# A change to a kernel

A Trainium2 kernel in Tile. Each change is traced through the code before it is run; then its result is given, and at the end why.

## The inputs

From the reference program:

~~~python
D_MODEL = 1024
BATCH = 1
SEQ = 2048
DEPTH = 1
DEC_BATCH = 1
DEC_SEQ = 32
PAST_LEN = 2048
CHUNK = 64
W_A = D_MODEL // 4
W_B = D_MODEL // 4
W_C = D_MODEL // 4
W_D = D_MODEL // 4
MIX_WIDTH = W_A + W_B + W_C + W_D
POOL_WINDOWS = (2, 4, 8, 16)
N_POOL = 4
POOL_GW = W_A // N_POOL
POOL_HIST = 15
H_B = 4
DH_B = W_B // H_B
BAND_CHUNKS = 8
ATTN_WINDOW = BAND_CHUNKS * CHUNK
REL_CLIP = 256
H_C = 4
DK_C = W_C // H_C
DV_C = W_C // H_C
CONV_W = 4
QKV_C = 3 * W_C
H_D = 4
DK_D = W_D // (2 * H_D)
DV_D = W_D // H_D
WK_D = H_D * DK_D
GLA_RANK = 16
GLA_GATE_NORM = 16.0
D_FF = 4 * D_MODEL
EPS = 1e-6
NEG_INF = -1e30
PROJ_SIZES = (W_A, 3 * W_B, QKV_C, W_C, H_C, H_C, WK_D, WK_D, W_D, W_D, GLA_RANK)
IN_COLS = W_A + 3 * W_B + QKV_C + W_C + 2 * H_C + 2 * WK_D + 2 * W_D + GLA_RANK
kernel_name = 'hybrid_streaming_encoder_step'
_drawn_inputs = setup_inputs
def setup_inputs(seed: int = 0) -> dict:
    key = jax.random.key(seed)
    ks = jax.random.split(key, 32)
    f32 = jnp.float32
    def nrm(i, shape, scale):
        return scale * jax.random.normal(ks[i], shape, f32)
    l_b = min(ATTN_WINDOW, PAST_LEN)
    dt = jnp.exp(jax.random.uniform(ks[20], (DEPTH, H_C), f32, math.log(1e-3), math.log(1e-1)))
    return {
        'x_prompt': nrm(0, (BATCH, SEQ, D_MODEL), 1.0),
        'x_sample': nrm(1, (DEC_BATCH, DEC_SEQ, D_MODEL), 1.0),
        'cache_pool': nrm(2, (DEPTH, DEC_BATCH, POOL_HIST, W_A), 1.0),
        'cache_attn_k': nrm(3, (DEPTH, DEC_BATCH, H_B, l_b, DH_B), 1.0),
        'cache_attn_v': nrm(4, (DEPTH, DEC_BATCH, H_B, l_b, DH_B), 1.0),
        'state_conv': nrm(5, (DEPTH, DEC_BATCH, CONV_W - 1, QKV_C), 1.0),
        'state_delta': nrm(6, (DEPTH, DEC_BATCH, H_C, DK_C, DV_C), DK_C ** -0.5),
        'state_gla': nrm(7, (DEPTH, DEC_BATCH, H_D, DK_D, DV_D), 1.0),
        'attn_norm_g': 1.0 + nrm(8, (DEPTH, D_MODEL), 0.05),
        'w_in': nrm(9, (DEPTH, D_MODEL, IN_COLS), D_MODEL ** -0.5),
        'pool_w': nrm(10, (DEPTH, N_POOL, POOL_GW, POOL_GW), POOL_GW ** -0.5),
        'pool_scale': 1.0 + nrm(11, (DEPTH, W_A), 0.1),
        'rel_bias': nrm(12, (DEPTH, H_B, 2 * REL_CLIP + 1), 0.5),
        'conv_w': nrm(13, (DEPTH, CONV_W, QKV_C), CONV_W ** -0.5),
        'a_log': jnp.log(jax.random.uniform(ks[14], (DEPTH, H_C), f32, 1.0, 16.0)),
        'dt_bias': dt + jnp.log(-jnp.expm1(-dt)),
        'delta_norm_g': 1.0 + nrm(15, (DEPTH, DV_C), 0.05),
        'gla_w_gk': nrm(16, (DEPTH, GLA_RANK, WK_D), GLA_RANK ** -0.5),
        'gla_b_gk': nrm(17, (DEPTH, WK_D), 0.1),
        'gla_norm_g': 1.0 + nrm(18, (DEPTH, DV_D), 0.05),
        'w_out': nrm(19, (DEPTH, MIX_WIDTH, D_MODEL), MIX_WIDTH ** -0.5),
        'mlp_norm_g': 1.0 + nrm(21, (DEPTH, D_MODEL), 0.05),
        'w_up': nrm(22, (DEPTH, D_MODEL, D_FF), D_MODEL ** -0.5),
        'w_down': nrm(23, (DEPTH, D_FF, D_MODEL), 0.5 * D_FF ** -0.5),
        'final_norm_g': 1.0 + nrm(24, (D_MODEL,), 0.05),
    }
def setup_inputs(seed=0):
    import zlib
    import numpy as np
    out = dict(_drawn_inputs(seed))
    spreads = {}
    factors = {'rel_bias': 3.312,
     'delta_norm_g': 4.427,
     'gla_norm_g': 4.211,
     'pool_scale': 2.687,
     'mlp_norm_g': 3.393}
    for name, (base, spread) in spreads.items():
        noise = np.random.default_rng([zlib.crc32(name.encode()), seed]).standard_normal(out[name].shape)
        drawn = base * np.exp(spread * noise) if base else spread * noise
        out[name] = jnp.asarray(drawn.astype(out[name].dtype))
    for name, factor in factors.items():
        out[name] = (out[name] * factor).astype(out[name].dtype)
    return out
~~~

## The kernel

This version passes the check below. Parts that the changes do not touch are left out, as marked.

~~~python
import math
from contextlib import ExitStack
import numpy as np
import concourse.bass as bass
import concourse.tile as tile
from concourse import mybir
F32 = mybir.dt.float32
F32R = mybir.dt.float32r
BF16 = mybir.dt.bfloat16
U8 = mybir.dt.uint8
AF = mybir.ActivationFunctionType
ALU = mybir.AluOpType
AX = mybir.AxisListType
PSUM = bass.MemoryType.PSUM
DRAM = bass.MemoryType.DRAM
P = 128
D = 1024
SEQ = 2048
NS = 32
NBLK = 4
# ... lines 21 to 31 left out
def _consts():
# ... lines 33 to 50 left out
    put("inv16", 1.0 / np.minimum(win[:, :, None], np.arange(1, 17)[None, None, :]))
    put("chunk", (p[:, None] // 64) == np.arange(2)[None, :])
    put("hm", (p[:, None] // 32) == np.arange(4)[None, :])
    put("par", ((p[:, None] // 32) % 2) == np.arange(2)[None, :])
# ... lines 55 to 60 stand in the diff
        kw = {} if bufs is None else {"bufs": bufs}
        self.t = pool.tile(shape, F32, name=f"{tag}_{k.uid()}", tag=tag, **kw)
        self.done = set()
        self.last = None
    def mm(self, out, r0, m, lhsT, rhs, bank=0):
        qs = {(bank, q) for q in range(r0 // 32, (r0 + m + 31) // 32)}
        have = qs & self.done
        assert not have or have == qs
        self.done |= qs
        return self.order(self.k.nc.tensor.matmul(out, lhsT, rhs, start=not have, stop=True, skip_group_check=True))
    def tr(self, out, src, n):
        return self.order(self.k.nc.tensor.transpose(out, src, self.k.c["ident"][:n, :n]))
    def order(self, ins):
        if self.last is not None:
            self.k.tc.add_manual_dep(
                ins.ins, self.last.ins.name,
                mybir.DependencyInfo(mybir.DependencyClass.NoSync, mybir.DependencyReason.DATA),
                reason="order in a bank")
        self.last = ins
        return ins
def bc(ap, shape):
    return ap.broadcast_to(shape)
class K:
    def __init__(self, tc, a):
        self.tc, self.nc, self.a = tc, tc.nc, a
        self.n = 0
# ... lines 87 to 93 stand in the diff
        return self.n
    def spawn(self, gen, must=True):
        w = next(gen, None)
        if w is not None:
            self.jobs.append([gen, w, must])
    def tick(self):
        for j in list(self.jobs):
            j[1] -= 1
            if j[1] <= 0:
                w = next(j[0], None)
                if w is None:
                    self.jobs.remove(j)
                else:
                    j[1] = w
    def drain(self, all=False):
        while any(j[2] or all for j in self.jobs):
            self.tick()
    def store(self, dst, src, wait=2, key=None):
        self.todo[key] = self.todo.get(key, 0) + 1
        def later():
            yield wait
            self.nc.scalar.dma_start(dst, src)
            self.todo[key] -= 1
        self.spawn(later())
    def ready(self, *keys):
        return all(k in self.done and not self.todo.get(k) for k in keys)
    def setup(self, ctx):
        nc, tc, a = self.nc, self.tc, self.a
        nc.scalar.preload_act_table_set("natural_log_exp_and_others")
        cp = ctx.enter_context(tc.tile_pool(name="cst", bufs=1))
        self.cp = cp
        self.dp = ctx.enter_context(tc.tile_pool(name="dram", bufs=1, space=DRAM))
        self.x2d = self.dp.tile([SEQ + NS, D], F32, name="x2d", tag="x2d")
# ... lines 127 to 139 left out
        self.ld = pool("ld", 4)
# ... lines 141 to 174 left out
    def bias(self):
# ... lines 176 to 190 left out
        for h in range(4):
            src = flat[h, 127:127 + 767 * P].rearrange("(p n) -> p n", n=767)[:, 0:640]
            nc.sync.dma_start(nb[:, h], src)
        nc.gpsimd.memset(nb[0:64, :, 576:640], BIG)
        nc.gpsimd.memset(nb[64:128, :, 0:64], BIG)
        self.done.add("st")
    def rstd(self, x, n):
        nc = self.nc
        j = self.sgt(528).bitcast(BF16)[:, 0:D]
        s = self.nk.tile([P, 1], F32, name="ss", tag="ss", bufs=4)
# ... lines 201 to 204 left out
    def split(self, hi, lo, src, scale=None, eng=None):
        nc = self.nc
        if scale is None:
            nc.scalar.copy(hi, src)
            (eng or nc.vector).tensor_tensor(lo, src, hi.bitcast(F32), ALU.subtract)
        else:
            nc.scalar.activation(hi, src, AF.Copy, scale=scale)
            nc.vector.scalar_tensor_tensor(lo, src, scale, hi.bitcast(F32), ALU.mult, ALU.subtract)
    def wtile(self):
        return self.wt.tile([P, 4 * 280], F32R, name="wt", tag="wt")
    def wdma(self, src, ncols):
        out = []
        for q in range(2):
            raw = self.ld.tile([P, 4 * 280], F32, name="ldt", tag="ld")[:, 0:4 * ncols]
# ... lines 219 to 244 stand in the diff
        w = sum(ns)
        for k2 in range(4):
            ps = PT(self, pool, [P, 512], tag)
# ... lines 248 to 253 left out
            for kk in range(2):
                k = 2 * k2 + kk
                self.split(dst[:, k, 0, o:o + w], dst[:, k, 1, o:o + w], ps.t[:, kk * w:kk * w + w], g[:, k:k + 1])
            yield 0.5 * len(ns)
    def xrows(self, b, u):
        if u == 0:
            xs = [self.ld.tile([P, 4 * 280], F32, name="xt", tag="ld")[:, 0:D] for _ in range(2)]
# ... lines 261 to 263 left out
        for z, x in enumerate(xs):
            self.nc.sync.dma_start(x, self.a["x_prompt_t"][2 * b + u][:, 4 * z:4 * z + 4, :])
        return xs
    def xnorm(self, b, xs, n):
        nc = self.nc
        add = nc.vector
        acc = None
        for x in xs:
            for z in range(0, 4, 2):
                sq = self.sgt()[:, 0:2 * n].rearrange("p (k n) -> p k n", k=2)
                nc.scalar.activation(sq, x[:, z:z + 2], AF.Square)
                if acc is None:
                    acc = sq
                else:
                    add.tensor_tensor(acc, acc, sq, ALU.add)
        f = acc[:, 0]
        add.tensor_tensor(f, f, acc[:, 1], ALU.add)
        yield 4
        ps = self.aux()
        ps.mm(ps.t[:, 0:n], 0, P, self.c["ones"], f)
        nc.scalar.activation(f, ps.t[:, 0:n], AF.Ln, bias=self.eps, scale=1.0 / D)
        nc.scalar.activation(f, f, AF.Exp, scale=-0.5)
        for x in xs:
            if b:
                nc.gpsimd.tensor_tensor(x, x, bc(f.unsqueeze(1), [P, 4, n]), ALU.mult)
            else:
                for z in range(4):
                    nc.vector.tensor_tensor(x[:, z], x[:, z], f, ALU.mult)
    def xsplit(self, xs, o, n):
        hT = self.hT.rearrange("p (k z n) -> p k z n", k=8, z=2)
        for k in range(8):
            self.split(hT[:, k, 0, o:o + n], hT[:, k, 1, o:o + n], xs[k // 4][:, k % 4], self.ag[:, k:k + 1])
    def gemm_fm(self, w, ct, hT, b, odd, halves):
        cs = slice(128 * ct, 128 * ct + 128)
        if b:
            ps = PT(self, self.pg, [P, 512], "g")
            for ts in (slice(0, 256), slice(256, 512)) if halves else (slice(0, 512),):
                for k in range(8):
                    hi, lo = w[k]
# ... lines 303 to 312 stand in the diff
            pt = [(S, S.t[:, 0:256], 0), (S, S.t[:, 512:800], 1)]
        else:
            pt = [(q, q.t[:, 0:w], 0) for w, q in ((256, PT(self, self.pg, [P, 512], "g")), (288, PT(self, self.pg, [P, 512], "g")))]
        for z, (q, t, bank) in enumerate(pt):
            ts = slice(256 * z, 256 + 288 * z)
            for k in range(8):
                hi, lo = w[k]
# ... lines 320 to 327 stand in the diff
        ps = PT(self, self.pg, [P, 512], "g")
        for k in range(8):
            hi, lo = w[k]
# ... lines 331 to 336 stand in the diff
            return self.wk.tile([P, 48], F32, name="sgs", tag="sgs", bufs=8)[:, 0:min(w, 48)]
        return self.wk.tile([P, 528], F32, name="sg", tag="sg", bufs=self.nsg)[:, 0:w]
    def aux(self):
        return PT(self, self.pa, [P, 512], "a")
    def spill_fm(self, seg, b, idx, src, n, key):
# ... lines 342 to 344 left out
        self.store(dst, src.rearrange("p (t w) -> p t w", w=w), key=(key, seg, b))
    def spill_tm(self, seg, t, idx, src, m, key):
        self.store(self.tmd[seg][t, 0:m, idx, :], src, key=(key, seg, t // 4))
    def conv(self, pieces, n, ct, tail, newtail):
        nc = self.nc
        w = self.cw
        acc = self.sgt(n=n)[:, :n]
        hist = tail[:, ct]
        for z, (ps, o, m) in enumerate(pieces):
            nc.vector.tensor_scalar_mul(acc[:, o:o + m], ps[:, :m], w[:, ct, 3:4])
            for j in (2, 1, 0):
                s = 3 - j
                nc.vector.scalar_tensor_tensor(acc[:, o + s:o + m], ps[:, 0:m - s], w[:, ct, j:j + 1], acc[:, o + s:o + m], ALU.mult, ALU.add)
                nc.vector.scalar_tensor_tensor(acc[:, o:o + s], hist[:, 3 - s:3], w[:, ct, j:j + 1], acc[:, o:o + s], ALU.mult, ALU.add)
            hist = newtail[:, ct] if z + 1 == len(pieces) else self.wk.tile([P, 3], F32, name="pt3", tag="pt3", bufs=2)
            nc.vector.tensor_copy(hist, ps[:, m - 3:m])
        e = self.sgt(n=n)[:, :n]
        nc.scalar.activation(e, acc, AF.Exp, scale=-1.0)
        nc.scalar.activation(e, e, AF.Ln, bias=self.one)
        nc.scalar.activation(e, e, AF.Exp, scale=-1.0)
        nc.gpsimd.tensor_tensor(acc, acc, e, ALU.mult)
        return acc
    def l2(self, seg, b, x, ct, n):
        nc = self.nc
        sq = self.sgt(n=n)[:, :n]
        nc.scalar.activation(sq, x, AF.Square)
        yield 4
        ps = self.aux()
        ps.mm(ps.t[:, :n], 0, P, self.c["bones"], sq)
        nc.scalar.activation(sq, ps.t[:, :n], AF.Ln, bias=self.eps)
        nc.scalar.activation(sq, sq, AF.Exp, scale=-0.5)
        nc.vector.scalar_tensor_tensor(x, x, 0.125 if ct < 2 else 1.0, sq, ALU.mult, ALU.mult)
        self.spill_fm(seg, b, 6 + ct, x, n, "c")
    def silu_tm(self, ps, g, m):
        nc = self.nc
        t = self.sgt()
        x, e = t[:m, 0:256], t[:m, 256:512]
        nc.scalar.activation(e, ps, AF.Exp, scale=-1.0)
        nc.vector.tensor_tensor(x.rearrange("p (h d) -> p h d", d=64), ps.rearrange("p (h d) -> p h d", d=64),
                                bc(g[:m].unsqueeze(1), [m, 4, 64]), ALU.mult)
# ... lines 385 to 388 left out
    def stage_in(self, b):
        nc, a = self.nc, self.a
# ... lines 391 to 397 stand in the diff
            raws = self.wdma(src[0], 256)
            self.xnext2 = self.xrows(0, 1)
            xs = self.tl.tile([P, D], F32, name="x0", tag="lc", bufs=1)[:, 0:8 * NS].rearrange("p (k n) -> p k n", k=8)
            xs = [xs[:, 0:4], xs[:, 4:8]]
            for z in range(2):
                nc.sync.dma_start(xs[z], a["x_sample_t"][:, 4 * z:4 * z + 4])
# ... lines 404 to 410 stand in the diff
                next(g)
        ws = {0: self.wnext}
        for seg, n in segs:
            abl[seg] = self.res.tile([P, max(1, n // 128), 24], F32, name="abl", tag=f"abl{seg}")
            tail[seg] = self.res.tile([P, 6, 3], F32, name="tail", tag=f"tail{seg}", bufs=2)
        ptail[0] = self.z3 if b == 0 else self.tail
        if b == 0:
            hist, hc = self.sgt(), (self.sgt(), self.sgt())
            nc.sync.dma_start(hist[0:15, 0:256], a["cache_pool"])
            for z in range(2):
                nc.sync.dma_start(hc[z][0:3, 0:384], a["state_conv"][:, 384 * z:384 * z + 384])
            ptail[1] = self.res.tile([P, 6, 3], F32, name="stail", tag="tail1", bufs=2)
            uh = self.res.tile([P, 2, 16], F32, name="uhs", tag="uh", bufs=2)
            def history():
                yield 1
                ps = self.aux()
                for q in range(2):
                    ps.tr(ps.t[:, 16 * q:16 * q + 15], hist[0:15, 128 * q:128 * q + 128], 15)
# ... lines 429 to 434 left out
        def sink_c(piece):
            def f(seg, n, ct, pieces):
                c6 = 2 * (piece - 3) + ct
                x = self.conv(pieces, n, c6, ptail[seg], tail[seg])
# ... lines 439 to 448 left out
        def sink_u(seg, n, ct, pieces):
            for ps, o, m in pieces:
                nc.scalar.copy(ua[seg][:, ct, 16 + o:16 + o + m], ps[:, :m])
        def sink_fm(idx, scales, key):
            def f(seg, n, ct, pieces):
                x = self.sgt(n=n)[:, :n]
                for ps, o, m in pieces:
                    if scales[ct] is None:
                        nc.vector.tensor_copy(x[:, o:o + m], ps[:, :m])
                    else:
                        nc.scalar.mul(x[:, o:o + m], ps[:, :m], scales[ct])
                self.spill_fm(seg, b, idx + ct, x, n, key)
            return f
        def sink_tm(idx, eng, key):
            def f(seg, i, t, m, ps):
                x = self.sgt()[:m, 0:256]
                (nc.scalar.copy if eng else nc.vector.tensor_copy)(x, ps[:m, 0:256])
                self.spill_tm(seg, t, idx, x, m, key)
            return f
        sinks = {("fm", 3): sink_c(3), ("fm", 4): sink_c(4), ("fm", 5): sink_c(5), ("zab", 0): sink_z,
                 ("tm", 0): sink_tm(0, 1, "a"), ("fm", 1): sink_fm(2, (-0.125, -0.125), "a"), ("fm", 2): sink_fm(4, (None, None), "a"),
                 ("tm", 1): sink_tm(2, 0, "g"), ("tm", 2): sink_g, ("fm", 6): sink_fm(12, (32 ** -0.5, None), "g"), ("fm", 0): sink_u}
        nfm = 0
        last = len(order) - 1
        ends = {m: max(order.index(k) for k in ks) for m, ks in (("z", [("zab", 0)]), ("a", [("tm", 0), ("fm", 1), ("fm", 2)]),
                                                                ("g", [("tm", 1), ("tm", 2), ("fm", 6)]))}
# ... lines 475 to 481 stand in the diff
                    norms = [self.xnorm(b + 1, self.xnext, 256)]
                    self.spawn(norms[0])
                elif z == last:
# ... lines 485 to 491 stand in the diff
                    ua[seg] = self.res.tile([P, 2, 16 + n], F32, name="ua", tag=f"ua{seg}")
                    if seg == 1:
# ... lines 494 to 498 left out
            if key[0] == "fm":
                gs = []
                for ct in range(2):
                    nfm += 1
                    gs.append(self.gemm_fm(w, ct, hT, b, nfm % 2 and ("a", 0, 0) not in self.done, z == 0))
                if z == 0:
                    for g in gs:
                        if b == 0 and g is gs[1]:
                            for n in norms:
# ... lines 508 to 525 stand in the diff
                                    pass
                                self.xsplit((self.xnext, self.xnext2)[i - 2], (0, 256)[i - 2], 256)
            for mark, e in ends.items():
                if z == e:
                    for seg, n in segs:
                        self.done.add((mark, seg, b))
            if key[0] == "zab":
                self.tail = tail[0]
                for seg, n in segs:
                    self.decay(seg, b, abl[seg], n)
                    self.spawn(self.gla_pre(seg, b, abl[seg], n))
                def pre_jobs():
                    while any(self.todo.get(("c", seg, b)) for seg, _ in segs):
                        yield 1
                    yield from self.delta_pre(b)
                self.spawn(pre_jobs())
            if key == ("fm", 0):
                for seg, n in segs:
                    if seg == 0 and b + 1 < NBLK:
                        self.uh = self.res.tile([P, 2, 16], F32, name="uh", tag="uh", bufs=2)
                        nc.vector.tensor_copy(self.uh, ua[0][:, :, n:n + 16])
                    self.spawn(self.pool_mix(seg, b, ua[seg], n, seg == 0 and b == 0), False)
        for seg, n in segs:
            if seg == 1:
                self.spawn(self.rows_out(ua[1], tail[1], n, a["o_pool_s"], a["o_conv_s"]), False)
            elif b == NBLK - 1:
                self.spawn(self.rows_out(ua[0], tail[0], n, a["o_pool_p"], a["o_conv_p"]), False)
    def pool_mix(self, seg, b, ua, n, first):
# ... lines 554 to 556 left out
        for q in range(2):
            u = ua[:, q]
            s2 = self.sgt(w=528, n=n)
            s4 = self.sgt(w=528, n=n)
            g.tensor_tensor(s2[:, 1:L], u[:, 1:L], u[:, 0:L - 1], ALU.add)
            if q == 0:
                g.tensor_tensor(s4[64:, 3:L], s2[64:, 3:L], s2[64:, 1:L - 2], ALU.add)
                g.tensor_copy(s4[:64, 16:L], s2[:64, 16:L])
            else:
                g.tensor_tensor(s4[:, 3:L], s2[:, 3:L], s2[:, 1:L - 2], ALU.add)
                g.tensor_tensor(s2[:, 7:L], s4[:, 7:L], s4[:, 3:L - 4], ALU.add)
                g.tensor_tensor(s4[64:, 16:L], s2[64:, 16:L], s2[64:, 8:L - 8], ALU.add)
# ... lines 569 to 609 left out
        S.done = set()
# ... lines 611 to 624 left out
        return self.wk.tile([P, 256], F32, name="sqo", tag="sqo", bufs=3)
# ... lines 626 to 685 left out
        ps = self.aux()
# ... lines 687 to 692 left out
    def decay(self, seg, b, z, n):
# ... lines 694 to 697 left out
        g, be, e = t[:m, :, 0:4], t[:m, :, 4:8], t[:m, :, 8:12]
# ... lines 699 to 710 left out
    def delta_pre(self, b):
        nc = self.nc
        v, wk, C = nc.vector, self.dk, self.c
# ... lines 714 to 718 left out
        def load(seg, T, t, m, cs, nch):
            c = self.tl.tile([P, 6, P], F32, name="lc", tag="lc", bufs=1, padded_shape=[P, 8, P])
            nc.sync.dma_start(c[:, :, :m], self.fmd[seg][T, :, 6:12, 0:m])
            return c
        def sums(seg, T, t, m, cs, nch):
            g = self.gb[seg][b][0][:, t]
            gt = wk.tile([P, 4, P], F32, name="gt", tag="gt")
            nc.gpsimd.tensor_tensor(gt[:m, :, :m], bc(g.unsqueeze(2), [m, 4, m]), bc(C["triu"][:m, :m].unsqueeze(1), [m, 4, m]), ALU.mult)
            return gt
        nxt = sums(*ent[0])
        c = load(*ent[0])
        yield 1
        for z, (seg, T, t, m, cs, nch) in enumerate(ent):
            chs = [slice(64 * q, 64 * q + cs) for q in range(nch)]
            g, be, egl = (x[:, t] for x in self.gb[seg][b])
# ... lines 734 to 741 left out
            dec = wk.tile([P, 4, 64], F32, name="dec", tag="dec")
            for q, ch in enumerate(chs):
                v.tensor_tensor(dec[ch, :, :cs], pbv[ch, :, 64 * q:64 * q + cs], bc(G[ch].unsqueeze(2), [cs, 4, cs]), ALU.subtract)
            eg = wk.tile([P, 2, P], F32, name="eg", tag="eg")
            for rr in range(2):
                nc.scalar.activation(eg[64 * rr:64 * rr + 64, :, :m], pbv[64 * rr:64 * rr + 64, rr::2, :m], AF.Exp)
            v.scalar_tensor_tensor(dec[:m, :, :cs], dec[:m, :, :cs], 0.0, bc(C["maskT"][:m, :cs].unsqueeze(1), [m, 4, cs]), ALU.min, ALU.add)
            nc.scalar.activation(dec[:m, :, :cs], dec[:m, :, :cs], AF.Exp)
            nc.gpsimd.tensor_copy(egl.rearrange("p (c h) -> p h c", c=2)[:, :, 0:nch], eg[:, :, cs - 1:m:cs])
            db = wk.tile([P, 4, 64], F32, name="db", tag="db")
            nc.gpsimd.tensor_tensor(db[:m, :, :cs], dec[:m, :, :cs], bc(be.unsqueeze(2), [m, 4, cs]), ALU.mult)
            qke = wk.tile([P, 4, P], F32, name="qke", tag="qke")
            nc.gpsimd.tensor_tensor(qke[:, 0:2, :m], c[:, 0:2, :m], eg[:, :, :m], ALU.mult)
            nc.gpsimd.tensor_tensor(qke[:, 2:4, :m], c[:, 2:4, :m], eg[:, :, :m], ALU.mult)
            self.store(self.fmd[seg][T, :, 15:19, 0:m], qke[:, :, :m], key=("d", seg, b))
            if z + 1 < len(ent):
                nxt = sums(*ent[z + 1])
            yield 1
            kvq = wk.tile([P, 3, 4, 64], F32, name="kvq", tag="kvq", padded_shape=[P, 4, 4, 64])
            at = wk.tile([P, 4, 64], F32, name="at", **({"tag": "at", "bufs": 4} if seg == 0 else {"tag": "U"}))
            if cs < 64:
                v.memset(kvq[:m, 2], 0.0)
            for rr in range(2):
# ... lines 765 to 773 left out
                v.tensor_tensor(kvq[:m, 2, rr::2, :cs], pv[:m, 0, :, :cs], dec[:m, rr::2, :cs], ALU.mult)
                v.tensor_tensor(at[:m, rr::2, :cs], pv[:m, 1, :, :cs], db[:m, rr::2, :cs], ALU.mult)
                if rr == 0:
                    v.tensor_tensor(kvq[:m, 0], h4(pq.t[:m, 256:512]), bc(dec[:m, :, cs - 1:cs], [m, 4, 64]), ALU.mult)
                else:
                    nc.scalar.copy(kvq[:m, 1], h4(pq.t[:m, 256:512]))
            self.store(self.tmd[seg][T, 0:m, 4:7, :], kvq[:m].rearrange("p x h j -> p x (h j)"), key=("d", seg, b))
# ... lines 781 to 784 left out
            ats.append(at)
            if z + 1 < len(ent):
                c = load(*ent[z + 1])
# ... lines 788 to 817 left out
        for z, (seg, T, t, m, cs, nch) in enumerate(ent):
            U = wk.tile([P, 4, 64], F32, name="U", tag="U")
# ... lines 820 to 840 left out
        for seg in {e[0] for e in ent}:
            self.done.add(("d", seg, b))
    def load_delta(self, seg, t, n):
# ... lines 844 to 846 left out
        tk = self.tl.tile([P, 5, 4, 64], F32, name="ltk", tag="ltk")
# ... lines 848 to 850 left out
    def delta(self, seg, tiles, nch, cs):
        nxt = self.load_delta(seg, tiles[0], nch * cs)
        yield
        for t in tiles:
            cur = nxt
            if t != tiles[-1]:
                nxt = self.load_delta(seg, t + 1, nch * cs)
            yield from self.delta_tile(seg, t, nch, cs, *cur)
    def delta_tile(self, seg, t, nch, cs, qke, tk):
# ... lines 860 to 862 left out
        v, wk = nc.vector, self.dc
        qe, ke = qke[:, 0:2], qke[:, 2:4]
        kd, vt, qk, U = (tk[:, z] for z in range(4))
        be, egl = (x[:, t % 4] for x in self.gb[seg][t // 4][1:3])
# ... lines 867 to 942 left out
        wk = self.gk
# ... lines 944 to 988 left out
    def gla(self, seg, tiles, nch, cs):
        nc = self.nc
        st = self.sg[seg]
        v, wk, C = nc.vector, self.gk, self.c
# ... lines 993 to 1055 left out
        for seg in range(2):
# ... lines 1057 to 1077 left out
        ps = self.aux()
# ... lines 1079 to 1093 left out
        ps = self.aux()
# ... lines 1095 to 1106 left out
    def out_proj(self, groups):
        nc, a = self.nc, self.a
        free = [self.hT[:, 2048 * z:2048 * z + 2048].rearrange("p (k z n) -> p k z n", k=8, z=2) for z in range(4)]
        queue = [t for g in groups for t in g]
        place = {}
        def load():
# ... lines 1113 to 1115 left out
            m, seg, q, _, _ = self.out_tile(t)
# ... lines 1117 to 1119 left out
            y = self.ld.tile([P, 4 * 280], F32, name="yt", tag="ld")
            yv = y[:, 0:8 * m].rearrange("p (k w) -> p k w", k=8)
            nc.sync.dma_start(yv, self.mixd[seg][q, :, :, 0:m])
            h = free.pop(0) if t < 16 else self.hT[:, 8192:].rearrange("p (k z n) -> p k z n", k=8, z=2)
            self.split(h[:, :, 0, 0:m], h[:, :, 1, 0:m], yv)
            place[t] = h
        def xload(q, t):
            m, seg, _, src, _ = self.out_tile(t)
            xr = self.xr.tile([P, 256], F32, name="xr", tag="xr")
            nc.sync.dma_start(xr[:m], src[:, 256 * q:256 * q + 256])
            return xr
        parts = [(g, q) for z, g in enumerate(groups) for q in (range(4), range(3, -1, -1))[z % 2]]
        units = [(z, t) for z, (g, q) in enumerate(parts) for t in g]
        new = lambda z: not z or parts[z][1] != parts[z - 1][1]
        wn = self.wload(a["w_o"][0], 256)
        for _ in groups[0]:
            load()
        nxt = xload(parts[0][1], units[0][1])
        for n, (z, t) in enumerate(units):
            g, q = parts[z]
            while t not in place:
                load()
                if t not in place:
                    yield 1.3
            if t == g[0] and new(z):
                w = wn
                ahead = next((y for y in range(z + 1, len(parts)) if new(y)), None)
                self.last_part = ahead is None
                wn = None if ahead is None else self.wload(a["w_o"][parts[ahead][1]], 256)
            xr = nxt
            if n + 1 < len(units):
# ... lines 1151 to 1171 stand in the diff
                if not work:
                    continue
                live = True
# ... lines 1175 to 1178 left out
                st[1] += (2.6 if w is None else w) * rate
                while st[1] >= 1.0 and work:
                    st[1] -= 1.0
                    if next(g, g) is g:
                        work.pop(0)
                        if not work or not work[0][0]():
                            break
# ... lines 1186 to 1189 left out
    def phase1(self):
        nc, tc, a = self.nc, self.tc, self.a
        self.right = ExitStack()
        pool = lambda n, b: self.right.enter_context(tc.tile_pool(name=n, bufs=b, side="right"))
        big, self.xr = pool("big", 1), pool("xr", 2)
        hT = big.tile([P, 8 * 2 * 544], F32R, name="hT", tag="hT")
        self.hT = hT
        with ExitStack() as ctx:
            pool = lambda n, b, **kw: ctx.enter_context(tc.tile_pool(name=n, bufs=b, **kw))
# ... lines 1199 to 1210 left out
            self.fmd = [self.dp.tile([nt, P, 19, w], F32, name=f"fmd{q}", tag=f"fmd{q}") for q, (nt, w) in enumerate(((16, P), (1, NS)))]
            self.tmd = [self.dp.tile([nt, w, 8, 256], F32, name=f"tmd{q}", tag=f"tmd{q}") for q, (nt, w) in enumerate(((16, P), (1, NS)))]
            self.mixd = [self.dp.tile([nt, P, 8, w], F32, name=f"mixd{q}", tag=f"mixd{q}") for q, (nt, w) in enumerate(((16, P), (1, NS)))]
# ... lines 1214 to 1217 left out
            def fill():
                for b in range(NBLK):
                    for z, w in enumerate(self.stage_in(b)):
# ... lines 1221 to 1225 left out
                yield from self.out_proj([[0, 1, 2, 3, 16], range(4, 8), range(8, 12), range(12, 15), [15]])
            def sample_delta():
                yield from self.delta(1, [0], 1, 32)
                self.delta_out(1, a["o_delta_s"])
# ... lines 1230 to 1245 stand in the diff
            self.delta_out(0, a["o_delta_p"])
            self.gla_out(0, a["o_gla_p"])
    def mlp_prep(self, blk, hT, pool, tag, psum, ptag, acc=None):
        nc = self.nc
        rows = self.mlp_rows(blk)
        def rows_in(g0):
            xs = []
            for z, (r, m) in list(enumerate(rows))[g0:g0 + 2]:
                x = pool.tile([P, 4 * 280], F32, name="xp", tag=tag)[:, 0:D]
                if acc is None:
                    nc.sync.dma_start(x[:m], self.x2d[r:r + m])
                    src = x
                else:
                    src = acc[z]
                s = self.rstd(src[:m], m)
                if acc is None and z % 2:
                    nc.gpsimd.tensor_scalar(x[:m], src[:m], s[:m], None, ALU.mult)
                else:
                    nc.vector.tensor_scalar(x[:m], src[:m], s[:m], None, ALU.mult)
                xs.append(x)
# ... lines 1266 to 1268 left out
        for g0 in range(0, len(rows), 2):
# ... lines 1270 to 1272 left out
            yield from self.xtrans(xs, [m for _, m in rows[g0:g0 + 2]], hT, 128 * g0, self.mg, psum, ptag)
    def mlp_rows(self, blk):
        return [(1024 * blk + 128 * i, 128) for i in range(8)] + ([(SEQ, NS)] if blk else [])
    def mlp_acc(self, blk, acc):
        for i, (r, m) in enumerate(self.mlp_rows(blk)):
            x = (self.ac if m == 128 else self.ac8).tile([P, D], F32, name="acc", tag=f"acc{i}")
            if m == 128:
                self.nc.sync.dma_start(x[:m], self.x2d[r:r + m])
            acc.append(x)
            yield
    def final(self, x, r, m):
        nc, a = self.nc, self.a
        s = self.rstd(x[:m], m)
        nc.vector.scalar_tensor_tensor(x[:m], x[:m], s[:m], self.fg[:m], ALU.mult, ALU.mult)
        self.store(a["o_y_p"][r:r + m] if r < SEQ else a["o_y_s"], x[:m], 5 if r < SEQ // 2 else 1)
    def phase2(self):
        nc, tc, a = self.nc, self.tc, self.a
        with ExitStack() as ctx:
            pool = lambda n, b, **kw: ctx.enter_context(tc.tile_pool(name=n, bufs=b, **kw))
# ... lines 1292 to 1297 left out
            def weights(src, shape):
                raw = self.ld.tile([P, 4 * 280], F32, name="wur", tag="ld")[:, 0:D]
                hi, lo = wtile(), wtile()
                view = (lambda x: x.rearrange("p (k f) -> p k f", k=8)) if shape else (lambda x: x)
                nc.sync.dma_start(view(raw), src)
                self.split(hi, lo, raw)
                return view(hi), view(lo)
# ... lines 1305 to 1309 left out
            hT = self.h2.tile([P, 8, 2, 1056], F32R, name="h2T", tag="h2T")
            with tc.tile_pool(name="xp", bufs=3, **early) as xp, tc.tile_pool(name="pt", bufs=4, space=PSUM) as pt:
                acc = []
                load = self.mlp_acc(0, acc)
                prep = self.mlp_prep(0, hT, xp, "xp", pt, "t", acc)
                first = []
# ... lines 1316 to 1326 stand in the diff
            self.right.close()
            self.fg = pool("fgp", 1).tile([P, D], F32, name="fg", tag="fg")
            nc.sync.dma_start(self.fg, bc(a["final_g"], [P, D]))
# ... lines 1330 to 1335 left out
            def mlp_up(f, hT, ntok):
                hi, lo = first.pop() if first else weights(a["w_up"][f], True)
                self.tick()
# ... lines 1339 to 1341 left out
                for ch in range(nch):
                    ts = slice(cw * ch, cw * ch + cw)
                    ps = PT(self, pu, [P, 512], "u")
                    for k in range(8):
                        ps.mm(ps.t[:, :cw], 0, P, hi[:, k], hT[:, k, 0, ts])
                        ps.mm(ps.t[:, :cw], 0, P, hi[:, k], hT[:, k, 1, ts])
                        ps.mm(ps.t[:, :cw], 0, P, lo[:, k], hT[:, k, 0, ts])
# ... lines 1349 to 1351 left out
                    n = min(ts.stop, 1024) - ts.start
                    hi_, lo_ = u[:, ts], u[:, 1088 + ts.start:1088 + ts.start + n]
                    nc.scalar.copy(hi_, rr[:, :cw])
# ... lines 1355 to 1358 left out
            def mlp_down(f2, us, acc, rows, side=None):
                ws = [weights(a["w_down"][128 * f:128 * f + 128], False) for f in (2 * f2, 2 * f2 + 1)]
                for i, (row, m) in enumerate(rows):
                    ts = slice(128 * i, 128 * i + m)
# ... lines 1363 to 1385 left out
                    if f2 == 15:
                        if m != 128:
                            self.fold(acc[i], row, m, pdn)
                        self.final(acc[i], row, m)
            for blk in range(2):
                rows = self.mlp_rows(blk)
                ntok = sum(m for _, m in rows)
                side = None
                us = None
                for f2 in range(17):
                    nxt = [mlp_up(f, hT, ntok) for f in (2 * f2, 2 * f2 + 1)] if f2 < 16 else None
                    if f2 == 15 and blk == 0:
                        hT = self.h2.tile([P, 8, 2, 1056], F32R, name="h2T", tag="h2T")
                        side = self.mlp_prep(1, hT, self.ld, "ld", pu, "u")
                        next(side)
                    if f2 == 1 and blk:
                        self.drain(True)
                        acc = []
                        for _ in self.mlp_acc(1, acc):
                            pass
                    if us is not None:
                        mlp_down(f2 - 1, us, acc, rows, side)
                    us = nxt
                for _ in side or ():
                    pass
            self.drain(True)
    def fold(self, x, row, m, pool):
        nc = self.nc
        res = self.ld.tile([P, 4 * 280], F32, name="rs", tag="ld")[:, 0:D]
        nc.sync.dma_start(res[:m], self.x2d[row:row + m])
        for half in range(2):
            cs = slice(512 * half, 512 * half + 512)
            ps = PT(self, pool, [P, 512], "d")
            ps.mm(ps.t[:m], 0, m, self.c["fold"][:2 * m, :m], x[:2 * m, cs])
            nc.vector.tensor_tensor(x[:m, cs], res[:m, cs], ps.t[:m], ALU.add)
def build(tc, a):
    with ExitStack() as ctx:
        ctx.enter_context(tc.manual_schedule(engines={mybir.EngineType.PE, mybir.EngineType.SP}))
        k = K(tc, a)
        k.setup(ctx)
        k.phase1()
        k.phase2()
OUTS = [("o_y_p", (SEQ, D)), ("o_y_s", (NS, D)), ("o_pool_p", (15, 256)), ("o_k_p", (4, 512, 64)), ("o_v_p", (4, 512, 64)),
# ... lines 1429 to 1432 left out
def layout(inputs):
# ... lines 1434 to 1437 left out
    fm = [w[:, 0:256], w[:, 256:512], w[:, 512:768], w[:, 1024:1280], w[:, 1280:1536], w[:, 1536:1792], w[:, 2056:2312]]
    tm = [w[:, 768:1024], w[:, 2312:2568], w[:, 2568:2824]]
    return {
# ... lines 1441 to 1448 left out
        "w_fm": np.stack([tiles(c) for c in fm]), "w_tm": np.stack([tiles(c) for c in tm]),
# ... lines 1450 to 1469 left out
~~~

## The check

Each version is built for the chip and then run in the instruction-level simulator with its race detector on. The run must end, and the outputs must be finite and agree with the reference within bounds. A version can fail by a data race, a semaphore race, a deadlock, NaN or inf, wrong values, a read of memory that it has not written, or a refusal by the build. The simulator fills memory that was never written with NaN and refuses most reads of bytes that still belong to an earlier tile. Tile gives a tile its slot at its first write; tiles of one tag take their slots in the order in which the code first writes them, while other ready work may be reordered; a deadlock over slots is found when the kernel is built.

## Change 1, to the kernel above

~~~diff
--- before.py
+++ after.py
@@ -55,6 +55,7 @@
     put("fold", (p[:, None] % 32) == np.arange(32)[None, :])
     return c
 ORDER = [("fm", 3), ("fm", 4), ("fm", 5), ("zab", 0), ("fm", 0), ("tm", 0), ("fm", 1), ("fm", 2), ("tm", 1), ("fm", 6), ("tm", 2)]
+ORDER0 = [("fm", 3), ("zab", 0), ("fm", 4), ("tm", 0), ("fm", 5), ("fm", 0), ("fm", 1), ("fm", 2), ("tm", 1), ("fm", 6), ("tm", 2)]
 class PT:
     def __init__(self, k, pool, shape, tag, bufs=None):
         self.k = k
@@ -87,7 +88,6 @@
         self.jobs = []
         self.nsg = 6
         self.todo = {}
-        self.kept = {}
         self.done = set()
     def uid(self):
         self.n += 1
@@ -219,26 +219,16 @@
             self.nc.sync.dma_start(raw, src[:, 4 * q:4 * q + 4, :])
             out.append(raw)
         return out
-    def wload(self, src, ncols, raws=None, keep=None):
+    def wload(self, src, ncols, raws=None):
         out = []
-        again = keep in self.kept
-        if keep is not None and not again:
-            self.kept[keep] = self.dp.tile([2, 2, P, 4 * 280], F32, name=f"wk{keep}", tag=f"wk{keep}")
         for q in range(2):
+            if raws is None:
+                raw = self.ld.tile([P, 4 * 280], F32, name="ldt", tag="ld")[:, 0:4 * ncols]
+                self.nc.sync.dma_start(raw, src[:, 4 * q:4 * q + 4, :])
+            else:
+                raw = raws[q]
             hi, lo = (t[:, 0:4 * ncols] for t in (self.wtile(), self.wtile()))
-            if again:
-                for z, t in enumerate((hi, lo)):
-                    self.nc.gpsimd.dma_start(t, self.kept[keep][q, z, :, 0:4 * ncols])
-            else:
-                if raws is None:
-                    raw = self.ld.tile([P, 4 * 280], F32, name="ldt", tag="ld")[:, 0:4 * ncols]
-                    self.nc.sync.dma_start(raw, src[:, 4 * q:4 * q + 4, :])
-                else:
-                    raw = raws[q]
-                self.split(hi, lo, raw)
-                if keep is not None:
-                    for z, t in enumerate((hi, lo)):
-                        self.store(self.kept[keep][q, z, :, 0:4 * ncols], t.bitcast(F32), 3)
+            self.split(hi, lo, raw)
             out.append((hi.rearrange("p (k n) -> p k n", k=4), lo.rearrange("p (k n) -> p k n", k=4)))
         return [(out[k // 4][0][:, k % 4], out[k // 4][1][:, k % 4]) for k in range(8)]
     def xtrans(self, xs, ns, dst, o, g, pool, tag):
@@ -303,10 +293,10 @@
                     ps.mm(ps.t[:, ts], 0, P, hi[:, cs], hT[:, k, 0, ts])
                     ps.mm(ps.t[:, ts], 0, P, hi[:, cs], hT[:, k, 1, ts])
                     ps.mm(ps.t[:, ts], 0, P, lo[:, cs], hT[:, k, 0, ts])
-                    if k == 3 and not halves:
-                        yield 2.6
+                    if k % 2 and k < 7 and not halves or k == 3 and halves:
+                        yield 1.3
                 if halves and ts.start == 0:
-                    yield 2.6
+                    yield None
             return [(0, 512, [(ps.t, 0, 512)])]
         if odd:
             S = PT(self, self.ps, [P, 1024], "s")
@@ -320,8 +310,12 @@
                 q.mm(t, 0, P, hi[:, cs], hT[:, k, 0, ts], bank=bank)
                 q.mm(t, 0, P, hi[:, cs], hT[:, k, 1, ts], bank=bank)
                 q.mm(t, 0, P, lo[:, cs], hT[:, k, 0, ts], bank=bank)
+                if k == 3:
+                    yield 1.3
             if z == 0:
-                yield 2.7
+                yield 1.3
+                if halves:
+                    yield None
         t0, t1 = pt[0][1], pt[1][1]
         return [(0, 512, [(t0, 0, 256), (t1[:, 0:256], 256, 256)]), (1, NS, [(t1[:, 256:288], 0, NS)])]
     def gemm_tm(self, w, hT, o, m, ncols):
@@ -331,6 +325,8 @@
             ps.mm(ps.t[:m, :ncols], 0, m, hT[:, k, 0, o:o + m], hi)
             ps.mm(ps.t[:m, :ncols], 0, m, hT[:, k, 0, o:o + m], lo)
             ps.mm(ps.t[:m, :ncols], 0, m, hT[:, k, 1, o:o + m], hi)
+            if k == 3:
+                yield 1.3
         return ps.t
     def sgt(self, w=512, n=512):
         if n <= NS:
@@ -391,7 +387,7 @@
         segs = [(0, 512)] + ([(1, NS)] if b == 0 else [])
         ua, abl, tail, ptail = {}, {}, {}, {}
         hT = self.hT.rearrange("p (k z n) -> p k z n", k=8, z=2)
-        order = ORDER
+        order = ORDER0 if b == 0 else ORDER
         src = [a["w_zab"] if k == "zab" else a["w_" + k][z] for k, z in order]
         ncols = lambda z: 280 if order[z][0] == "zab" else 256
         if b == 0:
@@ -404,7 +400,7 @@
             for _ in self.xnorm(0, self.xnext, 256):
                 pass
             self.xsplit(self.xnext, 0, 256)
-            self.wnext = self.wload(src[0], 256, raws, keep=0)
+            self.wnext = self.wload(src[0], 256, raws)
             self.late()
             norms = [self.xnorm(0, self.xnext2, 256), self.xnorm(0, xs, NS)]
             for g in norms:
@@ -475,7 +471,7 @@
         for z, key in enumerate(order):
             w = ws.pop(z)
             if z < last:
-                ws[z + 1] = self.wload(src[z + 1], ncols(z + 1), keep=z + 1)
+                ws[z + 1] = self.wload(src[z + 1], ncols(z + 1))
             if b + 1 < NBLK:
                 if z == last - 1:
                     self.xnext = self.xrows(b + 1, 0)
@@ -485,7 +481,7 @@
                     self.xnext2 = self.xrows(b + 1, 1)
                     norms.append(self.xnorm(b + 1, self.xnext2, 256))
                     self.spawn(norms[1])
-                    self.wnext = self.wload(src[0], 256, keep=0)
+                    self.wnext = self.wload(src[0], 256)
             sink = sinks[key]
             if key == ("fm", 0):
                 for seg, n in segs:
@@ -508,18 +504,23 @@
                                 next(n, None)
                             self.xsplit(self.xnext2, 256, 256)
                             self.xsplit(xs, 512, NS)
-                        yield next(g)
+                        for w_ in g:
+                            if w_ is None:
+                                break
+                            yield w_
+                        yield 1.3
                 for ct in range(2):
                     out = yield from gs[ct]
                     for seg, n, pieces in out:
                         sink(seg, n, ct, pieces)
-                    yield 2.6
+                    yield 1.3
             else:
                 for seg, n in segs[::-1]:
                     for i in range(max(1, n // 128)):
                         m = min(n, 128)
-                        sink(seg, i, 4 * b + i, m, self.gemm_tm(w, hT, 512 * seg + 128 * i, m, ncols(z)))
-                        yield 2.6
+                        ps = yield from self.gemm_tm(w, hT, 512 * seg + 128 * i, m, ncols(z))
+                        sink(seg, i, 4 * b + i, m, ps)
+                        yield 1.3
                         if z == last and b + 1 < NBLK and seg == 0:
                             if i > 1:
                                 for _ in norms[i - 2]:
@@ -1151,21 +1152,25 @@
                 y, u = units[n + 1]
                 nxt = xload(parts[y][1], u)
             m, seg, _, _, row = self.out_tile(t)
-            ps = self.gemm_tm(w, place[t], 0, m, 256)
+            ps = yield from self.gemm_tm(w, place[t], 0, m, 256)
             nc.vector.tensor_tensor(xr[:m], xr[:m], ps[:m, 0:256], ALU.add)
             self.store(self.x2d[row:row + m, 256 * q:256 * q + 256], xr[:m], 1)
             if z % 4 == 3 and t < 16:
                 free.append(place[t])
             load()
-            yield 2.6
+            yield 1.3
     def drive(self, fill, lanes):
         state = [[list(l), 0.0] for l in lanes]
         live = True
+        tk = 0.0
         while live:
             w = next(fill, None) if fill is not None else None
             if w is None:
                 fill = None
-            self.tick()
+            tk += 2.6 if w is None else w
+            if tk > 2.0:
+                tk = 0.0
+                self.tick()
             live = False
             for st in state:
                 work = st[0]
@@ -1230,16 +1235,16 @@
             def sample_gla():
                 yield from self.gla(1, [0], 1, 32)
                 self.gla_out(1, a["o_gla_s"])
-            U = 128.0
-            LP = 1.0
+            U = 126.0
+            LP = 1.15
             al = [(lambda: self.ready("st", ("a", 1, 0)), self.attn_sample(), 16 / 30)]
             dl = [(lambda: self.ready("st", ("d", 1, 0), ("z", 1, 0)), sample_delta(), 4 / 12)]
             gl = [(lambda: self.ready("st", ("gd", 1, 0), ("g", 1, 0)), sample_gla(), 6 / 12)]
             for b in range(NBLK):
                 ts = list(range(4 * b, 4 * b + 4))
                 al.append((lambda b=b: self.ready(("a", 0, b)), self.attn(ts), 50 / U * (LP if b == NBLK - 1 else 1.0)))
-                dl.append((lambda b=b: self.ready(("d", 0, b), ("z", 0, b)), self.delta(0, ts, 2, 64), 26 / U * (1.2 if b == NBLK - 1 else 1.0)))
-                gl.append((lambda b=b: self.ready(("gd", 0, b), ("g", 0, b)), self.gla(0, ts, 2, 64), 23 / U * (1.2 if b == NBLK - 1 else 1.0)))
+                dl.append((lambda b=b: self.ready(("d", 0, b), ("z", 0, b)), self.delta(0, ts, 2, 64), 26 / U * (1.3 if b == NBLK - 1 else 1.0)))
+                gl.append((lambda b=b: self.ready(("gd", 0, b), ("g", 0, b)), self.gla(0, ts, 2, 64), 23 / U * (1.3 if b == NBLK - 1 else 1.0)))
             self.fill = fill()
             self.drive(self.fill, [dl, al, gl])
             self.drain(True)
@@ -1316,11 +1321,11 @@
                 for z, _ in enumerate(self.fill):
                     if self.last_part and not first:
                         first.append(weights(a["w_up"][0], True))
-                    for _ in range(2):
-                        next(load, None)
-                    for _ in range(1 if z == 1 else 2 if z > 2 else 0):
+                    next(load, None)
+                    if z == 2 or z > 5:
                         next(prep, None)
-                    self.tick()
+                    if z % 2:
+                        self.tick()
                 for _ in prep:
                     self.tick()
                 self.drain(True)
~~~

### Trace

1. Hunks in order.
 - `ORDER0` added: a block-0 order with `("zab", 0)` at index 1, ahead of `("fm", 4)` (index 2) and `("fm", 5)` (index 4).
 - `self.kept` dropped. `wload` always loads raw weights into tag `ld` and splits them into tag `wt`; the DRAM copies and the GpSimd reloads go.
 - `gemm_fm`: more yields, and `yield None` marks the half point. PSUM tags `g` and `s`.
 - `gemm_tm`: becomes a generator with a yield at k == 3.
 - `stage_in`: uses `ORDER0` for b == 0, drops `keep=`, consumes gemms with `for w_ in g` and `yield from`.
 - `out_proj`: `yield from self.gemm_tm`, yield 1.3.
 - `drive`: ticks only once `tk > 2.0`.
 - Lane rates `U`, `LP` and 1.3.
 - Phase-2 prologue: one `load` step per trip, fewer `prep` steps and ticks.

2. Weight path. Could the `ld` slots (4) run out at z == last, where the old code reloaded key 0 from DRAM without `ld`? `xrows(b, 0)` takes two `ld` tiles, held until `xsplit` at i == 2. `wload(src[0], 256)` needs two more. The two raws of the previous `wload` are released by their own splits, issued earlier in the code. If `u == 1` used `ld` as well, the total would be six, but the printed `if u == 0:` gives `ld` only to that branch; the other branch is left out. On the printed lines it is 2 + 2 = 4, which fits. `raws` at the start of block 0 is still consumed through `raw = raws[q]`. No printed line outside `wload` and `__init__` uses `self.kept`.

3. Generator protocol. For b > 0 and `halves`, the first pass of `ts` yields 1.3 at k == 3, then `None`; the caller breaks and yields 1.3. `gs` still holds the generator, so `break` does not close it, and `yield from gs[ct]` resumes at `ts = slice(256, 512)`, which yields only 1.3 and then returns the list. For b == 0, z == 0 of the piece loop yields 1.3, 1.3, `None`; the second piece yields 1.3 once and returns. No `None` is left to reach `drive`, so `fill` is not cut short. Both callers of `gemm_tm` use `yield from`, and `ps.t` arrives as before. This closes.

4. PSUM accumulation. `mm` gives `start=not have` per bank and quadrant. A yield inside a k loop leaves the same PT open with the same `done` set, and other lanes write other PTs. The old code already yielded with a `g` tile half accumulated for b > 0, and with `S` open for b == 0. For `gemm_tm` it is new; whether lanes draw on `pg` is in left-out lines. No fault shows.

5. Phase-2 prologue. Does `prep` read `acc[z]` before it exists? At z = 2 three rows are appended and the first `prep` step uses `acc[0]`, `acc[1]`. From z = 6 there are seven, then eight. The tail of `fill` still holds at least the group `[15]`: four units with two yields each, hence about eight trips. Adequate, barring left-out lines.

6. The new order. What relies on `zab` following the three conv pieces? At the end of the `zab` item stand `self.tail = tail[0]`, `self.decay(...)`, the spawn of `gla_pre`, and `pre_jobs`:
 `while any(self.todo.get(("c", seg, b)) for seg, _ in segs): yield 1`
 followed by `yield from self.delta_pre(b)`.
 `self.tail` is a reference to the tile, filled later by fm 4 and fm 5 but read only in block 1, so that one closes. `decay` takes `abl[seg]`, written by the `zab` item itself. `ends` is computed from `order`, so its marks follow.

7. Does the `todo` wait cover fm 4 and fm 5? `todo[key]` rises only inside `store`, as `self.todo[key] = self.todo.get(key, 0) + 1`, reached through `spill_fm`. `conv` for channel tiles 2..5 runs from `sink_c(4)` and `sink_c(5)`, at z = 2 and z = 4 of `ORDER0`. When `pre_jobs` is spawned at the end of z = 1, neither has been called. Only fm 3 can be counted (c6 = 0 and 1).

8. Ticks by hand. In `zab` there are five units (sample, then four tiles), each yielding 1.3 twice; `tk` reaches 2.6, giving about five ticks. The last `l2` of fm 3 was spawned before them with `yield 4`. It resumes near the fourth tick, calls `spill_fm`, raises `todo`, and spawns a store with `wait=2`. That store goes out near the sixth tick, and `todo` returns to 0.
 The store precedes `pre_jobs` in `self.jobs`, so in that same tick `pre_jobs` can find 0 and go on.
 Meanwhile fm 4's first `gemm_fm` yields three times before its sink. If its `l2` is spawned there, `l2` itself waits four more ticks before touching `todo`. The count therefore reaches 0 before any fm 4 store exists. Had the count been 0 at spawn, the result would only be earlier.

9. What is then read? `delta_pre` runs `c = load(*ent[0])`:
 `nc.sync.dma_start(c[:, :, :m], self.fmd[seg][T, :, 6:12, 0:m])`.
 `l2` spills to `idx = 6 + ct`. At this time slots 6 and 7 are written; 8 and 9 (fm 4, keys) and 10 and 11 (fm 5, values) are not. In block 0 nothing earlier has filled them: `fmd` is a fresh DRAM tile.
 Could Tile hold the load back for them? It orders a read against writes already traced. The stores of fm 4 come later in the code, so they are made to wait for this read, not the reverse. Neither a data race nor a slot cycle follows.
 Could the left-out lines at the top of `delta_pre` wait? They are not printed; the printed guard is the one in `pre_jobs`. Lines of `sink_c` are also left out, but fm 4's sink has not run at this point.

10. Consequence. The simulator fills unwritten memory with NaN, and the DMA reads it for `c[:, 2:6]`. If the run went on, `nc.gpsimd.tensor_tensor(qke[:, 2:4, :m], c[:, 2:4, :m], eg[:, :, :m], ALU.mult)` would make NaN, `qke` would be stored to slots 15..18, and the key products written to `kvq` and `at` would multiply NaN through `dec` and `db`. Nothing would mask them: `ALU.min` is applied to `dec` before the product. The delta lane would then carry the NaN into its state and on into later rows. `fmd` is a fresh DRAM tile, and its bytes do not belong to another tile; the visible sign is NaN rather than a read reported as unwritten memory.

11. Remaining places. Blocks 1 to 3 use `ORDER`, with `zab` after fm 5. fm 5's `conv` output precedes five `zab` ticks, so the old argument largely holds. Lane rates change pace only, and the lanes wait on `ready`.

12. Weighing. The certain fault is step 9: in block 0 the `todo` guard opens while `fmd` slots 8..11 are unwritten. The build has no visible reason to refuse. The forecast is NaN on the way through `delta_pre`; the nearest alternative is that the same read is reported as unwritten memory.

Verdict before the run: it produces NaN or inf (chance of passing: 6 in 100).

### Result

The version produced NaN or inf.

~~~text
NonfiniteError: fmd0_125 has 65536 nan elements, 66.66666666666666%
~~~

## Trying a fix

Step 9 found this fault, with the early guard of steps 7 and 8. The message's 65536 NaN elements in fmd0_125 are 128 x 4 x 128, slots 8 to 11 of the six loaded, or 66.67%. The guard needs a mark that all three conv items ran, and a count that includes waiting l2 jobs.

~~~diff
--- before.py
+++ after.py
@@ -365,4 +365,6 @@
         sq = self.sgt(n=n)[:, :n]
         nc.scalar.activation(sq, x, AF.Square)
+        held = ("c", seg, b)
+        self.todo[held] = self.todo.get(held, 0) + 1
         yield 4
         ps = self.aux()
@@ -372,4 +374,5 @@
         nc.vector.scalar_tensor_tensor(x, x, 0.125 if ct < 2 else 1.0, sq, ALU.mult, ALU.mult)
         self.spill_fm(seg, b, 6 + ct, x, n, "c")
+        self.todo[held] -= 1
     def silu_tm(self, ps, g, m):
         nc = self.nc
@@ -468,4 +471,5 @@
         last = len(order) - 1
         ends = {m: max(order.index(k) for k in ks) for m, ks in (("z", [("zab", 0)]), ("a", [("tm", 0), ("fm", 1), ("fm", 2)]),
+                                                                ("c", [("fm", 3), ("fm", 4), ("fm", 5)]),
                                                                 ("g", [("tm", 1), ("tm", 2), ("fm", 6)]))}
         for z, key in enumerate(order):
@@ -537,5 +541,5 @@
                     self.spawn(self.gla_pre(seg, b, abl[seg], n))
                 def pre_jobs():
-                    while any(self.todo.get(("c", seg, b)) for seg, _ in segs):
+                    while not all(self.ready(("c", seg, b)) for seg, _ in segs):
                         yield 1
                     yield from self.delta_pre(b)
~~~

In block 0 the mark appears after fm 5 at index 4, and ready also waits for the held l2 jobs and for every counted store, so the load is issued after slots 6 to 11 are written. In later blocks the mark precedes zab. The left-out part of sink_c likely spills the values at once. The later start of delta_pre moves its tiles among other work, which leaves a small risk of a slot deadlock or of a second fault hidden so far. Chance of passing: 82 in 100.

The patched version passed the check.

The pass bears out the missing wait. `ORDER0` stays, and Tile sees the traced writes before the load. The patch cures the fault, giving up only `delta_pre`'s start before fm 5 in block 0. The `todo` count in `l2` was not tested without the new mark, so neither is proven alone. That `sink_c` spills the values at once is a guess at left-out lines. The patched version was not run on a chip.

## Why change 1 failed

The rule is in the code: a count of pending stores does not show that every producer has run. In all blocks the original `ORDER` protected these lines by placing `zab` after fm 5, so that the convolution pieces came before the guard was read; that order also needed enough ticks in between for the `l2` jobs to reach their `store`, since `l2` was not counted while it waited. By the code a chip would be harmed too: the load precedes the writes, so stale DRAM bytes would enter the delta computation (not run).

The trace in hindsight. Steps 7 to 9 decided it: the guard cannot see fm 4 and fm 5.

Step 11 is false in "five `zab` ticks": blocks 1 to 3 have only segment 0, hence four units, eight yields of 1.3, and four ticks. With the yield after the fm 5 sink there are nine yields, so four or five ticks; the last `l2`, with its `yield 4`, comes from fm 4 and has more. The patched version no longer leans on that margin, since `l2` is counted in `todo` before it waits.

The failing run settles step 9's doubt whether Tile or an unseen wait holds the load back: neither did. Step 10's later spread of NaN is not shown by the message, which already reports the load's source.

Step 2's `u == 1` branch, step 4's use of `pg` by lanes, step 5's trip count, and the spawning of `l2` in step 8 rested on left-out lines or a guess.

To carry over. When work items are reordered around a job that waits on a count of pending stores, check that, when the count is read, every producer of the bytes has registered its store or is covered by a separate mark, because a count of zero also describes a producer that has not run.
